# A change to a kernel

A Trainium2 kernel in raw Bass. Each change is traced through the code before it is run; then its result is given, and at the end why.

## The inputs

From the reference program:

~~~python
D_MODEL = 2048
BATCH = 1
SEQ = 256
DEPTH = 2
CHUNK = 64
EPS = 1e-6
A_BLOCK = 128
A_GROUPS = 4
A_WIDTH = D_MODEL // 2
A_GROUP_DIM = A_WIDTH // A_GROUPS
B_WINDOWS = (2, 4, 8, 16)
B_GROUPS = len(B_WINDOWS)
B_WIDTH = D_MODEL // 2
B_GROUP_DIM = B_WIDTH // B_GROUPS
EVEN_IN = 2 * A_WIDTH + B_WIDTH
EVEN_MIX = A_WIDTH + B_WIDTH
C_HEADS = 16
C_HEAD_DIM = 128
C_WIDTH = C_HEADS * C_HEAD_DIM
Q_BLOCK = 128
ODD_IN = 3 * C_WIDTH + C_HEADS
D_FF = 5632
CONV_WIDTH = 3
N_EVEN = (DEPTH + 1) // 2
N_ODD = DEPTH // 2
kernel_name = 'hybrid_gmlp_pool_fox_encoder'
_drawn_inputs = setup_inputs
def setup_inputs(seed: int = 0) -> dict:
    key = jax.random.key(seed)
    ks = jax.random.split(key, 20)
    f32 = jnp.float32
    def nrm(k, shape, scale):
        return jax.random.normal(k, shape, f32) * scale
    return {
        'x': nrm(ks[0], (BATCH, SEQ, D_MODEL), 1.0),
        'norm_mix_g': 1.0 + nrm(ks[1], (DEPTH, D_MODEL), 0.05),
        'norm_ffn_g': 1.0 + nrm(ks[2], (DEPTH, D_MODEL), 0.05),
        'final_norm_g': 1.0 + nrm(ks[3], (D_MODEL,), 0.05),
        'w_in_even': nrm(ks[4], (N_EVEN, D_MODEL, EVEN_IN), D_MODEL ** -0.5),
        'ln_v_g': 1.0 + nrm(ks[5], (N_EVEN, A_GROUPS, A_GROUP_DIM), 0.05),
        'ln_v_b': nrm(ks[6], (N_EVEN, A_GROUPS, A_GROUP_DIM), 0.02),
        'w_spatial': nrm(ks[7], (N_EVEN, A_GROUPS, A_BLOCK, A_BLOCK), A_BLOCK ** -0.5),
        'b_spatial': 1.0 + nrm(ks[8], (N_EVEN, A_GROUPS, A_BLOCK), 0.1),
        'w_pool': nrm(ks[9], (N_EVEN, B_GROUPS, B_GROUP_DIM, B_GROUP_DIM), B_GROUP_DIM ** -0.5),
        'pool_scale': 1.0 + nrm(ks[10], (N_EVEN, B_WIDTH), 0.1),
        'w_out_even': nrm(ks[11], (N_EVEN, EVEN_MIX, D_MODEL), EVEN_MIX ** -0.5),
        'w_in_odd': nrm(ks[12], (N_ODD, D_MODEL, ODD_IN), D_MODEL ** -0.5),
        'b_forget': jax.random.uniform(ks[13], (N_ODD, C_HEADS), f32, 1.0, 5.0),
        'w_out_odd': nrm(ks[14], (N_ODD, C_WIDTH, D_MODEL), C_WIDTH ** -0.5),
        'w_up': nrm(ks[15], (DEPTH, D_MODEL, 2 * D_FF), D_MODEL ** -0.5),
        'conv_w': nrm(ks[16], (DEPTH, CONV_WIDTH, 2 * D_FF), CONV_WIDTH ** -0.5),
        'conv_b': nrm(ks[17], (DEPTH, 2 * D_FF), 0.02),
        'w_down': nrm(ks[18], (DEPTH, D_FF, D_MODEL), D_FF ** -0.5),
    }
def setup_inputs(seed=0):
    import zlib
    import numpy as np
    out = dict(_drawn_inputs(seed))
    spreads = {}
    factors = {'ln_v_g': 3.074, 'ln_v_b': 7.312, 'conv_b': 3.409}
    for name, (base, spread) in spreads.items():
        noise = np.random.default_rng([zlib.crc32(name.encode()), seed]).standard_normal(out[name].shape)
        drawn = base * np.exp(spread * noise) if base else spread * noise
        out[name] = __import__('jax').numpy.asarray(drawn.astype(out[name].dtype))
    for name, factor in factors.items():
        out[name] = (out[name] * factor).astype(out[name].dtype)
    return out
~~~

## The kernel

This version passes the check below. Parts that the changes do not touch are left out, as marked.

~~~python
from contextlib import ExitStack
import concourse.bass as bass
from concourse import mybir
ALU = mybir.AluOpType
ACT = mybir.ActivationFunctionType
F32 = mybir.dt.float32
F32R = mybir.dt.float32r
AX_X = mybir.AxisListType.X
P = 128
RING = 4
LEAD = 3
PIECE = 2048
KC = 16
TOK = 256
# ... lines 15 to 20 left out
def build(nc, x_in, norm_mix_g, norm_ffn_g, final_norm_g, w_in_even, ln_v_g, ln_v_b, w_spatial,
# ... lines 22 to 25 left out
    HEADS = b_forget.shape[1]
# ... lines 27 to 62 left out
    with ExitStack() as ctx:
        def sb(name, shape, dt=F32):
            return ctx.enter_context(nc.sbuf_tensor(name, shape, dt))
        def sem(name):
            return ctx.enter_context(nc.semaphore(name))
        psT = ctx.enter_context(nc.psum_tensor("ps_turned", [P, 4, 512], F32))
        psA = ctx.enter_context(nc.psum_tensor("ps_straight", [P, 4, 512], F32))
        x = sb("x", [P, 2, D])
        H = sb("h_split", [P, KC, 2 * TOK], F32R)
        Y = sb("y_split", [P, KC, 2 * TOK], F32R)
        raw = sb("w_raw", [P, RING, PIECE])
        wh = sb("w_high", [P, RING, PIECE], F32R)
        wl = sb("w_low", [P, RING, PIECE], F32R)
# ... lines 76 to 82 left out
        small = sb("small", [P, 160])
        causal = sb("causal", [P, P])
        work = sb("work", [P, 5760])
        ssq = small[:, 0:8].rearrange("p (t n) -> p t n", t=2)
        ms, sd, rr, nt = (small[:, 8 + 2 * i:10 + 2 * i] for i in range(4))
        rstd = small[:, 16:18]
        vsum, vmu, vsq, vvar, vsd, vrr, vnt = (small[:, 24 + 8 * i:32 + 8 * i] for i in range(7))
        rmax, nmax, rsum, rinv = (small[:, 80 + 2 * i:82 + 2 * i] for i in range(4))
        cq = small[:, 88:120].rearrange("p (t h) -> p t h", t=2)
        inv_count = small[:, 120:136]
        both_parts = small[0:2 * HEADS, 136:136 + HEADS]
        spare = work[:, 3584:4096].rearrange("p (m t) -> p m t", m=2)
        z = work[:, 0:2048].rearrange("p (t d) -> p t d", t=2)
        rows = work[0:88, 5184:5312]
        conv_rows = work[0:2 * FT, 2048:3072].rearrange("p (l j c) -> p l j c", l=2, j=4)
        WT = work[:, 2048:2560].rearrange("p (g t) -> p g t", g=AG)
        WTsum = work[:, 2560:3072].rearrange("p (g t) -> p g t", g=AG)
        bs = work[:, 3072:3584].rearrange("p (g t) -> p g t", g=AG)
        pp, pa, pb = (work[:, 4096 + 544 * i:4640 + 544 * i].rearrange("p (m t) -> p m t", m=2) for i in range(3))
# ... lines 102 to 121 left out
        final_g = work[:, 0:2048]
        scaled = raw[:, 0:2, :]
        s_raw = [sem(f"raw_landed{i}") for i in range(RING)]
        s_x = [sem(f"x_landed{i}") for i in range(4)]
        s_gains = sem("mixer_gains_landed")
        s_rows = sem("rows_landed")
        s_conv = sem("conv_rows_landed")
        s_sp = sem("spatial_landed")
        s_bs = sem("spatial_bias_landed")
        s_wf = sem("forget_weights_landed")
        s_fg = sem("final_gain_landed")
# ... lines 133 to 141 stand in the diff
        s_vec = sem("vectors_turned")
        s_cols = sem("columns_ready")
        s_spT = sem("spatial_turned")
        s_WT = sem("spatial_weights_ready")
        s_wsum = sem("spatial_sums_done")
# ... lines 147 to 149 left out
        s_turn_hi = sem("turned_high")
        s_turned = sem("h_ready")
# ... lines 152 to 208 left out
        s_last = sem("last_sums_done")
        s_xlast = sem("last_sums_added")
        s_sqlast = sem("last_squares_summed")
# ... lines 212 to 216 left out
        s_out = sem("out_stored")
        s_vc = sem("vector_chain")
        s_ac = sem("scalar_chain")
        def quad(w, q, c):
            return w[:, 4 * q:4 * q + 4, 512 * c:512 * c + 512]
# ... lines 222 to 227 stand in the diff
        @block.sync
        def _(sp):
            def load(c, src, r=0):
                if not (isinstance(r, int) and c < RING):
                    sp.wait_ge(s_low, at(c - RING + 1, 12, r))
                kk = src.shape[1]
                sp.dma_start(raw[:, c % RING, :].rearrange("p (k n) -> p k n", k=kk), src)\
                    .then_inc(s_raw[c % RING], 16)
            for c in range(2):
                for q in range(4):
                    if c == 0 and q == 0:
# ... lines 239 to 246 stand in the diff
                        sp.dma_start(x[:, :, 512 * q:512 * q + 512], X_IN[:, :, 512 * q:512 * q + 512])\
                            .then_inc(s_x[q], 16)
                    load(N_V0 + 4 * c + q, quad(W_IN0, q, 2 + c))
                if c == 0:
                    sp.dma_start(rows[32:64, :], norm_ffn_g.rearrange("l (m p) -> (l m) p", p=P)).then_inc(s_rows, 16)
                    sp.dma_start(rows[64:72, :], pool_scale[0].rearrange("(m p) -> m p", p=P)).then_inc(s_rows, 16)
                    sp.dma_start(rows[72:80, :], ln_v_g[0].rearrange("g (m p) -> (g m) p", p=P)).then_inc(s_rows, 16)
                    sp.dma_start(rows[80:88, :], ln_v_b[0].rearrange("g (m p) -> (g m) p", p=P)).then_inc(s_rows, 16)
                    for l in range(2):
                        sp.dma_start(conv_rows[:, l, 0:3, :], conv_w[l].rearrange("j (m p) -> m j p", p=P)).then_inc(s_conv, 16)
                        sp.dma_start(conv_rows[:, l, 3, :], conv_b[l].rearrange("(m p) -> m p", p=P)).then_inc(s_conv, 16)
                    sp.dma_start(w_sp, w_spatial[0].rearrange("g t s -> t g s")).then_inc(s_sp, 16)
                    sp.dma_start(bs, b_spatial[0:1, :, :].to_broadcast([P, AG, P])).then_inc(s_bs, 16)
# ... lines 260 to 267 left out
            for n, (c, q) in enumerate(OUT0_ORDER):
                load(N_OUT0 + n, quad(W_OUT0, q, c))
            def load_ffn(l):
                B = N_FFN[l]
                def panels(c, g, pair, r=0):
                    for j, first in enumerate((0, FF)):
                        for k in range(2):
                            col = value(sp, at(512 * g + 256 * pair + first, 512, r))
                            load(c + 2 * j + k, W_UP[l][:, 8 * k:8 * k + 8, bass.ds(col, 256)], r)
                def down(c, g, r=0):
                    row = value(sp, at(4 * g, 4, r))
# ... lines 279 to 284 left out
                with sp.Fori(0, NG - 2) as r:
# ... lines 286 to 293 left out
            def load_heads(r):
                first = N_MIX1 - 12
                col = value(sp, at(2 * D - 512, 512, r))
                for q in range(4):
                    load(first + q, W_IN1[:, 4 * q:4 * q + 4, bass.ds(col, 512)], r)
                for pair in range(2):
                    for j in range(2):
                        col = value(sp, at(256 * pair + D * j - 512, 512, r))
                        for k in range(2):
                            load(first + 4 + 4 * pair + 2 * j + k, W_IN1[:, 8 * k:8 * k + 8, bass.ds(col, 256)], r)
            with sp.Fori(1, 5) as r:
                load_heads(r)
            for n, (c, q) in enumerate(OUT1_ORDER):
                load(N_OUT1 + n, quad(W_OUT1, q, c))
            load_ffn(1)
            for t in range(2):
                for h in range(2):
                    sp.wait_ge(s_fin0, 2 * t + h + 1)
                    sp.dma_start(OUT[:, t, 640 * h:640 * h + 640], scaled[:, t, 640 * h:640 * h + 640]).then_inc(s_out, 16)
            sp.wait_ge(s_out, 96)
        @block.gpsimd
        def _(pool):
# ... lines 316 to 338 left out
            def bias_tile(m, r=0):
# ... lines 340 to 346 left out
                for h in range(2):
                    ins = pool.tensor_tensor(diagonal[:, h], diagonal[:, h], causal[:, :].unsqueeze(1).to_broadcast([P, 2, P]), ALU.add)
# ... lines 349 to 353 left out
        def _(a):
            def fenced(ins, s, count):
                ins.then_inc(s, 1)
                a.wait_ge(s, count)
            chain = [0]
            def link(ins):
                chain[0] += 1
                fenced(ins, s_ac, chain[0])
            def high(c, r=0):
# ... lines 363 to 365 left out
                a.wait_ge(s_raw[s], at(16 * (c // RING + 1), 16 * 12 // RING, r))
                if not (isinstance(r, int) and c < RING):
                    a.wait_ge(s_used, at(c - RING + 1, 12, r))
                a.activation(wh[:, s, :], raw[:, s, :], ACT.Copy).then_inc(s_high, 1)
            def copy_low_half(q, slot, c, r=0, bank=None):
# ... lines 371 to 374 left out
                src = psT[:, 2 * slot:2 * slot + 2, TOK:] if bank is None else psA[:, bank:bank + 2, TOK:]
                fenced(a.activation(spare, src, ACT.Copy), s_spare, at(q + 1, 4, r))
            def squares(s, n):
# ... lines 378 to 385 left out
                for t in range(2):
                    ins = a.activation(spare.rearrange("p m t -> p (m t)"), x[:, t, 512 * n:512 * n + 512], ACT.Square,
                                       accum_out=ssq[:, t, n:n + 1])
                    if t == 0:
                        link(ins)
                fenced(ins, s_sq, 4 * s + n + 1)
            def turned_high(s, n):
                if s == 0 and n == 0:
                    a.wait_ge(s_turn_a, 1)
                else:
# ... lines 396 to 405 stand in the diff
                a.wait_ge(s_ms, s + 1)
                fenced(a.activation(sd, ms, ACT.Sqrt), s_sd, s + 1)
            a.dma_start(rows[0:32, :], norm_mix_g.rearrange("l (m p) -> (l m) p", p=P)).then_inc(s_gains, 16)
            a.wait_ge(s_const, 3)
            link(a.activation(small[:, 136:152], ones[:, 0:16], ACT.Square))
# ... lines 411 to 417 stand in the diff
                if n < LEAD:
                    high(n)
            def gelu_v(c):
                a.wait_ge(s_used, N_V0 + 4 * c + 4)
                if c == 0:
                    a.wait_ge(s_diag, 1)
                for t in range(2):
                    for g in range(2):
                        i = 4 * t + 2 * c + g
                        ins = a.activation(z[:, t, 512 * c + GD * g:512 * c + GD * g + GD],
                                           psA[:, 2 * c + t, GD * g:GD * g + GD], ACT.Gelu,
                                           scale=rstd[:, t:t + 1], accum_out=vsum[:, i:i + 1])
                fenced(ins, s_z, c + 1)
            def z_squares(t):
                a.wait_ge(s_mu, 1)
                for g in range(AG):
                    i = 4 * t + g
                    ins = a.activation(pb[:, 0, 0:GD], z[:, t, GD * g:GD * g + GD], ACT.Square,
                                       bias=vmu[:, i:i + 1], accum_out=vsq[:, i:i + 1])
                    if g < AG - 1:
                        link(ins)
                fenced(ins, s_zsq, t + 1)
            def pooled_high(j):
                a.wait_ge(s_p, j + 1)
                fenced(a.activation(Y[:, 2 * j:2 * j + 2, 0:TOK], pa[:, :, 16:], ACT.Copy), s_phi, j + 1)
            def yb_high(j):
                a.wait_ge(s_added, Q_WPOOL + j + 1)
                for m in range(2):
                    i = 2 * j + m
                    ins = a.activation(Y[:, 8 + i, 0:TOK], wp_sum[j % 2][:, m, :], ACT.Copy, scale=cols[:, 64 + i:65 + i])
# ... lines 448 to 451 left out
            def ya_high(j):
# ... lines 453 to 455 left out
                fenced(a.activation(Y[:, 2 * j:2 * j + 2, 0:TOK], ub, ACT.Copy), s_yahi, j + 1)
            for n in range(N_OUT0 + 16):
# ... lines 458 to 480 left out
                if n in (N_WPOOL - 1, N_WPOOL):
                    for j in (0, 1) if n < N_WPOOL else (2, 3):
                        if j < 3:
                            a.wait_ge(s_wp, j + 1)
                        copy_low_half(Q_WPOOL + j, 0, n if j == 3 else None, bank=2 * (j % 2))
# ... lines 486 to 516 left out
            def ffn(l):
# ... lines 518 to 553 left out
                for k in range(16):
# ... lines 555 to 580 left out
                    if k == 10 and l == 1:
                        a.wait_ge(s_actlo, 4 * NG)
                        a.dma_start(final_g, final_norm_g.unsqueeze(0).to_broadcast([P, D])).then_inc(s_fg, 16)
# ... lines 584 to 588 left out
            def head_exp(hh, r=0):
                a.wait_ge(s_mx, at(hh + 1, 4, r))
                a.activation(probs[:, 0:P], probs[:, 0:P], ACT.Exp, bias=nmax[:, 0:1], accum_out=rsum[:, 0:1])
                fenced(a.activation(probs[:, P:3 * P], probs[:, P:3 * P], ACT.Exp, bias=nmax[:, 1:2],
                                    accum_out=rsum[:, 1:2]), s_exp, at(hh + 1, 4, r))
            def head_probsT(hh, bank, r=0):
# ... lines 595 to 597 left out
                fenced(a.activation(probsT, bank[:, 0:3 * P], ACT.Copy), s_ptc, at(hh + 1, 4, r))
            def head_high(hh, bank, r=0):
                a.wait_ge(s_att, at(hh + 1, 4, r))
                fenced(a.activation(Y[:, bass.ds(at(hh, 4, r), 1), 0:TOK].rearrange("p a t -> p (a t)"), bank[:, 0:TOK],
                                    ACT.Copy), s_atthi, at(hh + 1, 4, r))
            def heads_of_group(first, r=0):
                c = N_MIX1 + 12 * first
                for k in range(12):
# ... lines 606 to 611 left out
                    if first == 0 and k == 2:
                        a.wait_ge(s_f, 1)
                        fenced(a.activation(fT, psA[0:2 * HEADS, 2, :], ACT.Copy), s_fT, 1)
                    if first == 0 and k == 3:
                        a.wait_ge(s_fl, 1)
                        link(a.activation(fe, fe, ACT.Exp))
                        fenced(a.activation(fe, fe, ACT.Ln, bias=1.0), s_fe, 1)
                    if first and k in (0, 2, 4):
                        head_probsT(hh - 3 + k // 2, psA[:, 3, :], r)
                    if first and k in (1, 3, 5):
                        head_high(hh - 3 + k // 2, psA[:, 3, :], r)
                    if k == 10:
                        head_probsT(hh, psA[:, 3, :], r)
                    if k == 11:
                        head_high(hh, psA[:, 3, :], r)
                    high(c + k + LEAD, r)
                    if k == 5:
# ... lines 629 to 633 left out
                        for t in range(2):
                            ins = a.activation(v[:, t, :], psA[:, t, :], ACT.Copy, scale=rstd[:, t:t + 1])
# ... lines 636 to 646 left out
            OB, PB, O14 = psT[:, 3, :], psT[:, 3, :], psT[:, 1, :]
            for k in range(16):
                if k == 0:
                    head_probsT(13, psA[:, 3, :])
# ... lines 651 to 657 left out
                    turned_high(3, {8: 0, 9: 1, 13: 2}[k])
                high(N_OUT1 + k + LEAD)
                if k in (1, 3):
                    head_exp(14 + k // 2)
                if k in (7, 8, 12):
                    squares(3, {7: 0, 8: 1, 12: 2}[k])
            ffn(1)
            def last_square(t, n):
                i = 4 * t + n
                a.wait_ge(s_xlast, i + 1)
                fenced(a.activation(spare.rearrange("p m t -> p (m t)"), x[:, t, 512 * n:512 * n + 512], ACT.Square,
                                    accum_out=ssq[:, t, n:n + 1]), s_sqlast, i + 1)
            def last_root(t):
                a.wait_ge(s_mslast, t + 1)
                fenced(a.activation(sd[:, t:t + 1], ms[:, t:t + 1], ACT.Sqrt), s_sdlast, t + 1)
            def finish(t):
                a.wait_ge(s_final, t + 1)
                fenced(a.activation(scaled[:, t, 1280:D], scaled[:, t, 1280:D], ACT.Copy, scale=rstd[:, t:t + 1]),
                       s_fin1, t + 1)
                a.dma_start(OUT[:, t, 1280:D], scaled[:, t, 1280:D]).then_inc(s_out, 16)
# ... lines 678 to 687 left out
        def _(ve):
            def fenced(ins, s, count):
                ins.then_inc(s, 1)
                ve.wait_ge(s, count)
            chain = {"n": 0, "r": 0, "step": 0}
            def link(ins):
                chain["n"] += 1
                fenced(ins, s_vc, at(chain["n"], chain["step"], chain["r"]))
            def low(c, r=0):
# ... lines 697 to 699 left out
                ve.wait_ge(s_high, at(c + 1, 12, r))
                if not (isinstance(r, int) and c < RING):
                    ve.wait_ge(s_used, at(c - RING + 1, 12, r))
                ve.tensor_tensor(wl[:, s, :], raw[:, s, :], wh[:, s, :].bitcast(F32), ALU.subtract).then_inc(s_low, 1)
            def add_halves(to, q, slot, r=0, bank=None):
                ve.wait_ge(s_spare, at(q + 1, 4, r))
                src = psT[:, 2 * slot:2 * slot + 2, 0:TOK] if bank is None else psA[:, bank:bank + 2, 0:TOK]
                fenced(ve.tensor_tensor(to, src, spare, ALU.add), s_added, at(q + 1, 4, r))
            def per_token(ap, factor):
                return ve.tensor_tensor(ap, ap, factor.unsqueeze(1).to_broadcast([P, 2, TOK]), ALU.mult)
            def split_low(y, src, high_done, count, signal):
                ve.wait_ge(high_done, count)
                fenced(ve.tensor_tensor(Y[:, y:y + 2, TOK:], src, Y[:, y:y + 2, 0:TOK].bitcast(F32), ALU.subtract),
                       signal, count)
# ... lines 714 to 729 stand in the diff
                for t in range(2):
                    xc = x[:, t, 512 * n:512 * n + 512]
                    ins = ve.tensor_tensor(xc, xc, psA[:, 2 * (i % 2) + t, :], ALU.add)
                fenced(ins, s_xadd, at(i + 1, 4, r))
            def mean_square(s):
                ve.wait_ge(s_sq, 4 * s + 4)
                link(ve.tensor_reduce(ms, ssq, AX_X, ALU.add))
                fenced(ve.tensor_scalar(ms, ms, 1.0 / D, EPS, ALU.mult, ALU.add), s_ms, s + 1)
            def refined_rsqrt(out_, var, root_, y, t, last=None, count=1):
                link(ve.reciprocal(y, root_))
                link(ve.tensor_tensor(t, y, y, ALU.mult))
                link(ve.tensor_tensor(t, t, var, ALU.mult))
                link(ve.tensor_scalar(t, t, -0.5, 1.5, ALU.mult, ALU.add))
                ins = ve.tensor_tensor(out_, y, t, ALU.mult)
                if last is None:
                    link(ins)
                else:
                    fenced(ins, last, count)
            def spread_rstd(s):
                ve.wait_ge(s_sd, s + 1)
                refined_rsqrt(rstd, ms, sd, rr, nt)
                for t in range(2):
                    ins = ve.tensor_scalar(diag[:, t, :], ident[:, :], rstd[:, t:t + 1], None, ALU.mult)
                fenced(ins, s_diag, s + 1)
            def take_rstd(s):
                ve.wait_ge(s_bc, s + 1)
                bank = psA[:, 3, :] if s else psT[:, 1, :]
                fenced(ve.tensor_copy(rstdT[:, :], bank[:, 0:TOK]), s_rstd, s + 1)
            ve.wait_ge(s_vec, 1)
            fenced(ve.tensor_copy(cols[:, 0:32], psA[:, 2, 0:32]), s_cols, 1)
# ... lines 760 to 763 left out
            def spatial_weights():
                for l in range(2):
                    ve.wait_ge(s_vec, l + 2)
                    if l == 0:
                        link(ve.tensor_copy(cols[:, 32:88], psT[:, 2, 8 * FT + 32:8 * FT + 88]))
                    link(ve.tensor_copy(taps[:, l, :, :], psT[:, 2 + l, 0:4 * 2 * FT].rearrange("p (j m) -> p j m", j=4)))
                ve.wait_ge(s_spT, 1)
                link(ve.tensor_copy(WT, psT[:, 0, :].rearrange("p (g t) -> p g t", g=AG)))
                fenced(ve.memset(WT[64:P, :, 0:64], 0.0), s_WT, 1)
            ve.wait_ge(s_const, 4)
            def pool_windows(j):
                W = 2 << j
                add_halves(pp[:, :, 16:], Q_POOL + j, j % 2)
                link(per_token(pp[:, :, 16:], rstdT[:, :]))
                src, bufs = pp, [pb, pa] if j % 2 else [pa, pb]
                if j > 0:
                    ve.wait_ge(s_phi, j)
                for i in range(j + 1):
                    sh, dst = 1 << i, bufs[i % 2]
                    lo = 2 * sh if i < j else 16
                    link(ve.tensor_tensor(dst[:, :, lo:], src[:, :, lo:], src[:, :, lo - sh:272 - sh], ALU.add))
                    src = dst
                assert src is pa
                link(ve.tensor_tensor(pb[:, :, 16:15 + W], pa[:, :, 16:15 + W],
                                      inv_count[:, 0:W - 1].unsqueeze(1).to_broadcast([P, 2, W - 1]), ALU.mult))
                link(ve.scalar_tensor_tensor(out=pa[:, :, 16:], in0=pa[:, :, 16:], scalar=1.0 / W, in1=pp[:, :, 16:],
                                             op0=ALU.mult, op1=ALU.subtract))
                fenced(ve.tensor_tensor(pa[:, :, 16:15 + W], pb[:, :, 16:15 + W], pp[:, :, 16:15 + W], ALU.subtract),
                       s_p, j + 1)
            def yb_low(j):
                ve.wait_ge(s_ybhi, j + 1)
                for m in range(2):
                    i = 2 * j + m
                    ins = ve.scalar_tensor_tensor(out=Y[:, 8 + i, TOK:], in0=wp_sum[j % 2][:, m, :], scalar=cols[:, 64 + i:65 + i],
                                                  in1=Y[:, 8 + i, 0:TOK].bitcast(F32), op0=ALU.mult, op1=ALU.subtract)
# ... lines 799 to 990 left out
            def head_probs(hh, r=0):
                ve.wait_ge(s_exp, at(hh + 1, 4, r))
                link(ve.reciprocal(rinv, rsum))
                ve.tensor_scalar(probs[:, 0:P], probs[:, 0:P], rinv[:, 0:1], None, ALU.mult)
                fenced(ve.tensor_scalar(probs[:, P:3 * P], probs[:, P:3 * P], rinv[:, 1:2], None, ALU.mult),
                       s_pr, at(hh + 1, 4, r))
            def head_low(hh, bank, r=0):
                ve.wait_ge(s_atthi, at(hh + 1, 4, r))
                y = bass.ds(at(hh, 4, r), 1)
                fenced(ve.tensor_tensor(Y[:, y, TOK:].rearrange("p a t -> p (a t)"), bank[:, 0:TOK],
                                        Y[:, y, 0:TOK].rearrange("p a t -> p (a t)").bitcast(F32), ALU.subtract),
                       s_attlo, at(hh + 1, 4, r))
            def heads_of_group(first, r=0):
                c, hh = N_MIX1 + 12 * first, 4 * first
                for k in range(12):
# ... lines 1006 to 1010 left out
                    if first and k in (1, 3, 5):
                        head_low(hh - 3 + k // 2, psA[:, 3, :], r)
                    if first and k in (1, 3):
                        head_logits(hh - 2 + k // 2, psA[:, 2, :], r)
                        head_probs(hh - 2 + k // 2, r)
                    if k == 11:
                        head_low(hh, psA[:, 3, :], r)
                    if k in (9, 11):
                        head_logits(hh + (k - 9) // 2, psA[:, 2, :], r)
                        head_probs(hh + (k - 9) // 2, r)
                    low(c + k + LEAD, r)
                    if first == 0 and k == 1:
                        take_rstd(2)
                        link(ve.tensor_scalar(q_rstdT, rstdT[:, :], float(P) ** -0.5, None, ALU.mult))
                    if first == 0 and k == 2:
                        ve.wait_ge(s_ft, 1)
                        for t in range(2):
                            link(ve.scalar_tensor_tensor(out=fl[:, t, :], in0=psA[:, 2, 16 * t:16 * t + 16],
                                                         scalar=rstd[:, t:t + 1], in1=bf, op0=ALU.mult, op1=ALU.add))
                        fenced(ve.scalar_tensor_tensor(out=fe, in0=fl, scalar=-1.0, in1=fl, op0=ALU.mult, op1=ALU.min),
# ... lines 1031 to 1035 left out
                    if first == 0 and k == 4:
                        ve.wait_ge(s_c, 1)
                        link(ve.tensor_copy(cq, psA[:, 2, 0:32].rearrange("p (t h) -> p t h", t=2)))
                        fenced(ve.tensor_scalar(cneg, psA[0:HEADS, 3, 0:TOK], -1.0, None, ALU.mult), s_cq, 1)
# ... lines 1040 to 1048 left out
            for k in range(16):
                if k == 1:
                    head_low(13, psT[:, 1, :])
                if k in (3, 5):
                    head_low(13 + k // 2, psT[:, 3, :])
                if k in (1, 3):
                    head_logits(14 + k // 2, psT[:, 2, :])
                    head_probs(14 + k // 2)
                if k in (8, 9, 13):
                    turned_low(3, {8: 0, 9: 1, 13: 2}[k])
                low(N_OUT1 + k + LEAD)
                if k in (6, 7, 11, 15):
                    c = {6: 0, 7: 1, 11: 2, 15: 3}[k]
                    add_to_x(A_OUT1 + c, c, N_OUT1 + k)
            ffn(1)
            def last_add(t, n):
                i = 4 * t + n
                ve.wait_ge(s_last, i + 1)
                xc = x[:, t, 512 * n:512 * n + 512]
                fenced(ve.tensor_tensor(xc, xc, (psT if t else psA)[:, n, :], ALU.add), s_xlast, i + 1)
                if i == 0:
                    ve.wait_ge(s_fg, 16)
                ins = ve.tensor_tensor(scaled[:, t, 512 * n:512 * n + 512], xc, final_g[:, 512 * n:512 * n + 512], ALU.mult)
                if n == 3:
                    link(ins)
            def last_mean_square(t):
                ve.wait_ge(s_sqlast, 4 * t + 4)
                link(ve.tensor_reduce(ms[:, t:t + 1], ssq[:, t, :], AX_X, ALU.add))
                fenced(ve.tensor_scalar(ms[:, t:t + 1], ms[:, t:t + 1], 1.0 / D, EPS, ALU.mult, ALU.add), s_mslast, t + 1)
            def finish(t):
                one = slice(t, t + 1)
                ve.wait_ge(s_sdlast, t + 1)
                refined_rsqrt(rstd[:, one], ms[:, one], sd[:, one], rr[:, one], nt[:, one], last=s_final, count=t + 1)
                for h in range(2):
                    part = scaled[:, t, 640 * h:640 * h + 640]
                    ve.tensor_scalar(part, part, rstd[:, one], None, ALU.mult).then_inc(s_fin0, 1)
            for n in range(4):
# ... lines 1086 to 1094 left out
        def _(pe):
            def turned_half(c, k, slot, acts, r=0):
                s = c % RING
                hi = wh[:, s, :].rearrange("p (k n) -> p k n", k=8)
                lo = wl[:, s, :].rearrange("p (k n) -> p k n", k=8)
                pe.wait_ge(s_high, at(c + 1, 12, r))
                for m in range(2):
                    for kk in range(8):
                        K = 8 * k + kk
                        pe.matmul(psT[:, 2 * slot + m, :], hi[:, kk, P * m:P * m + P], acts[:, K, :], start=(K == 0),
                                  stop=False, skip_group_check=True)
                pe.wait_ge(s_low, at(c + 1, 12, r))
                for m in range(2):
                    for kk in range(8):
                        K = 8 * k + kk
                        ins = pe.matmul(psT[:, 2 * slot + m, TOK:], lo[:, kk, P * m:P * m + P], acts[:, K, 0:TOK],
                                        start=False, stop=(K == KC - 1), skip_group_check=True)
                ins.then_inc(s_used, 1)
            def turned_panel(c, slot, acts, r=0):
                for k in range(2):
                    hi = wh[:, (c + k) % RING, :].rearrange("p (k n) -> p k n", k=8)
                    pe.wait_ge(s_high, at(c + k + 1, 12, r))
                    for m in range(2):
                        for kk in range(8):
                            K = 8 * k + kk
                            pe.matmul(psT[:, 2 * slot + m, :], hi[:, kk, P * m:P * m + P], acts[:, K, :],
                                      start=(K == 0), stop=False, skip_group_check=True)
                for k in range(2):
                    lo = wl[:, (c + k) % RING, :].rearrange("p (k n) -> p k n", k=8)
                    pe.wait_ge(s_low, at(c + k + 1, 12, r))
                    for m in range(2):
                        for kk in range(8):
                            K = 8 * k + kk
                            ins = pe.matmul(psT[:, 2 * slot + m, TOK:], lo[:, kk, P * m:P * m + P], acts[:, K, 0:TOK],
                                            start=False, stop=(K == KC - 1), skip_group_check=True)
                    ins.then_inc(s_used, 1)
            def straight_quad(c, slot, acts, k0, first, last, r=0):
                s = c % RING
                hi = wh[:, s, :].rearrange("p (k n) -> p k n", k=4)
                lo = wl[:, s, :].rearrange("p (k n) -> p k n", k=4)
                def product(t, kk, weights, al, begin, end):
                    a0 = P * t + (TOK if al else 0)
                    return pe.matmul(psA[:, 2 * slot + t, :], acts[:, k0 + kk, a0:a0 + P], weights[:, kk, :],
                                     start=begin, stop=end)
                pe.wait_ge(s_high, at(c + 1, 12, r))
# ... lines 1140 to 1144 left out
                for t in range(2):
                    for kk in range(4):
                        ins = product(t, kk, lo, False, False, last and kk == 3)
                ins.then_inc(s_used, 1)
            def transpose_x(s, n):
# ... lines 1150 to 1153 left out
                            pe.wait_ge(s_attlo, HEADS)
                else:
                    pe.wait_ge(s_turned, 4 * s + n - 1)
                if s:
                    pe.wait_ge(s_xadd, X_READY[s] + n + 1)
# ... lines 1159 to 1166 stand in the diff
                                           x[:, t, 512 * n + P * kk:512 * n + P * kk + P], ident[:, :])
                ins.then_inc(s_turn, 1)
            def spread(s):
                pe.wait_ge(s_diag, s + 1)
                bank = psA[:, 3, :] if s else psT[:, 1, :]
                for t in range(2):
                    ins = pe.matmul(bank[:, P * t:P * t + P], ones[:, :], diag[:, t, :], start=(t == 0), stop=True,
                                    skip_group_check=True)
                ins.then_inc(s_bc, 1)
            def warm(count):
                for _ in range(count):
                    pe.matmul(psA[:, 3, 0:P], ident[:, :], ones[:, :], start=True, stop=True)
            def first_quad():
                hi = wh[:, 0, :].rearrange("p (k n) -> p k n", k=4)
                lo = wl[:, 0, :].rearrange("p (k n) -> p k n", k=4)
                for kk in range(4):
# ... lines 1183 to 1191 stand in the diff
                            pe.matmul(psA[:, t, :], H[:, kk, al + P * t:al + P * t + P], hi[:, kk, :],
                                      start=(kk == 0 and al == 0), stop=False)
                pe.wait_ge(s_low, 1)
                for t in range(2):
                    for kk in range(4):
                        ins = pe.matmul(psA[:, t, :], H[:, kk, P * t:P * t + P], lo[:, kk, :], start=False, stop=False)
                ins.then_inc(s_used, 1)
            pe.wait_ge(s_const, 3)
            warm(6)
# ... lines 1201 to 1207 stand in the diff
                    if n == 0:
                        first_quad()
                    else:
                        if c == 0:
                            pe.wait_ge(s_turned, q + 1)
# ... lines 1213 to 1215 left out
                    if n == 3:
                        pe.wait_ge(s_rows, 16 * 4)
                        pe.transpose(psT[:, 2, 8 * FT:8 * FT + 88], rows, ident[0:88, 0:88])
                        pe.wait_ge(s_conv, 16 * 4)
                        for l in range(2):
                            for j in range(4):
                                ins = pe.transpose(psT[:, 2 + l, 2 * FT * j:2 * FT * j + 2 * FT], conv_rows[:, l, j, :],
# ... lines 1223 to 1225 left out
                        for g in range(AG):
                            ins = pe.transpose(psT[:, 0, P * g:P * g + P], w_sp[:, g, :], ident[:, :])
# ... lines 1228 to 1230 left out
                    if n == 6:
                        pe.wait_ge(s_WT, 1)
                        pe.matmul(psT[:, 0, :], ones[:, :], WT.rearrange("p g t -> p (g t)"), start=True, stop=True)\
# ... lines 1234 to 1240 left out
            def pool_product(g):
                s = N_WPOOL % RING
                hi = wh[:, s, :].rearrange("p (k n) -> p k n", k=8)
                lo = wl[:, s, :].rearrange("p (k n) -> p k n", k=8)
# ... lines 1245 to 1250 left out
                for m in range(2):
                    bank = psA[:, 2 * (g % 2) + m, :]
                    for kk in range(2):
                        K = 2 * g + kk
                        pe.matmul(bank, hi[:, K, P * m:P * m + P], Y[:, K, :], start=(kk == 0), stop=False,
                                  skip_group_check=True)
                        ins = pe.matmul(bank[:, TOK:], lo[:, K, P * m:P * m + P], Y[:, K, 0:TOK], start=False,
                                        stop=(kk == 1), skip_group_check=True)
                ins.then_inc(s_wp if g < 3 else s_used, 1)
            for j in range(4):
# ... lines 1261 to 1267 left out
                if j == 1:
                    pe.wait_ge(s_zn, 1)
                    pe.wait_ge(s_added, Q_WPOOL + 4)
                    for g in range(AG):
                        for m in range(2):
                            for b in range(2):
                                c0 = TOK * m + P * b
                                ins = pe.matmul(psA[:, g, c0:c0 + P], z[:, b, GD * g + P * m:GD * g + P * m + P],
                                                WT[:, g, :], start=(c0 == 0), stop=True, skip_group_check=True)
                    ins.then_inc(s_gate, 1)
            for n, (c, q) in enumerate(OUT0_ORDER):
# ... lines 1279 to 1284 left out
                straight_quad(N_OUT0 + n, c % 2, Y, 4 * q, n % 4 == 0, n % 4 == 3)
# ... lines 1286 to 1292 left out
            def down(l, g, c, r=0, frm=0, transposes=False):
# ... lines 1294 to 1297 left out
                for n in range(4):
                    i = A_FFN[l] + 4 * g + n
                    pe.wait_ge(s_xadd, at(i - 1, 4, r))
                    straight_quad(c + n, n % 2, Y, 4 * frm, True, True, r)
                    if transposes and n >= 1:
                        transpose_x(2, n - 1)
            def last_down(c):
                pe.wait_ge(s_actlo, 4 * NG)
                pe.wait_ge(s_added, Q_FFN[1] + 4 * NG)
                for t in range(2):
                    for n in range(4):
                        if t == 0 and n % 2 == 0:
                            pe.wait_ge(s_xadd, A_FFN[1] + 4 * (NG - 2) + 3 + n // 2)
                        bank, s = (psT if t else psA)[:, n, :], (c + n) % RING
                        hi = wh[:, s, :].rearrange("p (k n) -> p k n", k=4)
                        lo = wl[:, s, :].rearrange("p (k n) -> p k n", k=4)
                        if t == 0:
                            pe.wait_ge(s_high, c + n + 1)
                        for kk in range(4):
                            a0 = P * t
                            pe.matmul(bank, Y[:, 4 + kk, a0:a0 + P], hi[:, kk, :], start=(kk == 0), stop=False)
                            pe.matmul(bank, Y[:, 4 + kk, TOK + a0:TOK + a0 + P], hi[:, kk, :], start=False, stop=False)
                        if t == 0:
                            pe.wait_ge(s_low, c + n + 1)
                        for kk in range(4):
                            ins = pe.matmul(bank, Y[:, 4 + kk, P * t:P * t + P], lo[:, kk, :], start=False, stop=(kk == 3))
                        ins.then_inc(s_last, 1)
            def ffn(l):
                B, s = N_FFN[l], 1 + 2 * l
                pe.wait_ge(s_turned, 4 * s + 3)
                turned_half(B, 0, 0, H)
                transpose_x(s, 3)
                turned_half(B + 1, 0, 1, H)
                pe.wait_ge(s_turned, 4 * s + 4)
                turned_half(B + 2, 1, 0, H)
                spread(s)
# ... lines 1334 to 1351 left out
            def scores(hh, bank, group, r=0):
# ... lines 1353 to 1360 left out
                pe.matmul(bank[:, 0:P], qT[:, m, 0:P], kT[:, m, 0:P], start=True, stop=True, skip_group_check=True)
                pe.matmul(bank[:, P:3 * P], qT[:, m, P:TOK], kT[:, m, :], start=False, stop=True,
                          skip_group_check=True).then_inc(s_sc, 1)
            def turn_probs(hh, bank, r=0):
# ... lines 1365 to 1367 left out
                for b in range(3):
                    ins = pe.transpose(bank[:, P * b:P * b + P], probs[:, P * b:P * b + P], ident[:, :])
                ins.then_inc(s_pt, 1)
            def attend(hh, bank, group, r=0):
# ... lines 1372 to 1374 left out
                pe.matmul(bank[:, 0:TOK], v[:, 0, f:f + P], probsT[:, 0:TOK], start=True, stop=False,
                          skip_group_check=True)
                pe.matmul(bank[:, P:TOK], v[:, 1, f:f + P], probsT[:, TOK:3 * P], start=False, stop=True,
                          skip_group_check=True).then_inc(s_att, 1)
            def forget_sums():
                pe.wait_ge(s_wfs, 2)
                pe.wait_ge(s_turned, 12)
                for k in range(KC):
                    ins = pe.matmul(psA[0:2 * HEADS, 2, :], wf_split[:, k, :], H[:, k, :], start=(k == 0),
                                    stop=(k == KC - 1))
                ins.then_inc(s_f, 1)
            def turn_forget_sums():
                pe.wait_ge(s_fT, 1)
                pe.wait_ge(s_wfs, 3)
                for t in range(2):
                    for part in range(2):
                        c0 = TOK * part + P * t
                        ins = pe.matmul(psA[:, 2, HEADS * t:HEADS * t + HEADS], fT[:, c0:c0 + P],
                                        both_parts, start=(part == 0), stop=(part == 1),
                                        skip_group_check=True)
                ins.then_inc(s_ft, 1)
            def cumulate():
                pe.wait_ge(s_lf, 1)
                pe.wait_ge(s_const, 6)
                c0, c1 = psA[:, 2, 0:HEADS], psA[:, 2, HEADS:2 * HEADS]
# ... lines 1400 to 1407 left out
            def heads_of_group(first, r=0):
                c, hh = N_MIX1 + 12 * first, 4 * first
                for k in range(12):
                    if k < 4:
                        if first == 0:
                            pe.wait_ge(s_turned, 8 + k + 1)
# ... lines 1414 to 1418 left out
                    else:
                        j = (k - 4) // 2
                        q = Q_MIX1 + 4 * first + j
                        if k % 2 == 0:
                            if first or j >= 2:
                                pe.wait_ge(s_added, at(q - 1, 4, r))
                            else:
                                pe.wait_ge(s_turned, 12)
# ... lines 1427 to 1492 left out
~~~

## The check

Each version is built for the chip and then run in the instruction-level simulator with its race detector on. The run must end, and the outputs must be finite and agree with the reference within bounds. A version can fail by a data race, a semaphore race, a deadlock, NaN or inf, wrong values, a read of memory that it has not written, or a refusal by the build. The simulator fills memory that was never written with NaN and refuses most reads of bytes that still belong to an earlier tile. The race detector takes semaphore waits and drains, with what follows from them, as order. Queue order serves between TensorE's matmuls and transposes, except in the row-tile case below; on another engine it does not order a compute instruction's write after an earlier compute instruction's read, whatever the distance. It also counts as data races, when nothing orders them, two engines on one PSUM bank and 32-partition quadrant, reads included; two matmuls from different row tiles of one tiling mode into one bank and quadrant; and two Pool instructions in which different Q7 cores both read or both write the same 16 partitions, the cores being counted from each operand's start partition. A wait on an engine's compute instruction covers its earlier compute instructions. Most reads of SBUF or PSUM bytes last written under another tensor's name are refused, padding included.

## Change 1, to the kernel above

~~~diff
--- before.py
+++ after.py
@@ -133,9 +133,11 @@
         s_high = sem("high_ready")
         s_x_a = sem("first_half_of_x_chunk0_landed")
         s_raw_a = sem("first_half_of_piece0_landed")
-        s_high_a = sem("first_half_of_piece0_high")
-        s_turn_a = sem("first_half_of_chunk0_turned")
-        s_turned_a = sem("first_half_of_chunk0_h_ready")
+        s_high_a = sem("first_quarter_of_piece0_high")
+        s_high_b = sem("middle_quarters_of_piece0_high")
+        s_turn_a = sem("first_quarters_of_chunk0_turned")
+        s_turn_hi_a = sem("first_quarter_of_chunk0_high")
+        s_turned_a = sem("first_quarters_of_chunk0_h_ready")
         s_low = sem("low_ready")
         s_used = sem("piece_used")
         s_const = sem("constants_ready")
@@ -222,6 +224,8 @@
         def half(w, k, c):
             return w[:, 8 * k:8 * k + 8, c:c + 256]
         def turned_bank(s, n, kk):
+            if s == 0 and n == 0:
+                return psT[:, kk, 0:TOK]
             ps, b = (psA, 0) if n == 3 and s in (1, 3) else (psT, 2 * (n % 2))
             return ps[:, b + kk // 2, TOK * (kk % 2):TOK * (kk % 2) + TOK]
         block = ctx.enter_context(nc.Block())
@@ -239,8 +243,8 @@
                         piece0 = raw[:, 0, :].rearrange("p (k n) -> p k n", k=4)
                         src = quad(W_IN0, 0, 2)
                         sp.dma_start(x[:, :, 0:256], X_IN[:, :, 0:256]).then_inc(s_x_a, 16)
+                        sp.dma_start(piece0[:, 0:2, :], src[:, 0:2, :]).then_inc(s_raw_a, 16)
                         sp.dma_start(x[:, :, 256:512], X_IN[:, :, 256:512]).then_inc(s_x[0], 16)
-                        sp.dma_start(piece0[:, 0:2, :], src[:, 0:2, :]).then_inc(s_raw_a, 16)
                         sp.dma_start(piece0[:, 2:4, :], src[:, 2:4, :]).then_inc(s_raw[0], 16)
                         continue
                     if c == 0:
@@ -396,10 +400,16 @@
                     a.wait_ge(s_turn, 4 * s + n + 1)
                 for kk in range(4):
                     k = 4 * n + kk
+                    if s == 0 and n == 0 and kk == 1:
+                        a.wait_ge(s_turn_a, 2)
                     if s == 0 and n == 0 and kk == 2:
+                        a.wait_ge(s_raw_a, 16)
+                        a.activation(wh[:, 0, 0:512], raw[:, 0, 0:512], ACT.Copy).then_inc(s_high_a, 1)
                         a.wait_ge(s_turn, 1)
                     ins = a.activation(H[:, k, 0:TOK], turned_bank(s, n, kk),
                                        ACT.Copy, scale=cols[:, GAIN[s] + k:GAIN[s] + k + 1])
+                    if s == 0 and n == 0 and kk == 0:
+                        ins.then_inc(s_turn_hi_a, 1)
                     if kk % 2:
                         fenced(ins, s_turn_hi, 8 * s + 2 * n + kk // 2 + 1)
             def root(s):
@@ -411,7 +421,7 @@
             a.wait_ge(s_cols, 1)
             turned_high(0, 0)
             a.wait_ge(s_raw[0], 16)
-            a.activation(wh[:, 0, PIECE // 2:], raw[:, 0, PIECE // 2:], ACT.Copy).then_inc(s_high, 1)
+            a.activation(wh[:, 0, 1536:], raw[:, 0, 1536:], ACT.Copy).then_inc(s_high, 1)
             squares(0, 0)
             for n in range(1, 4):
                 turned_high(0, n)
@@ -714,16 +724,24 @@
             def turned_low(s, n):
                 for kk in range(4):
                     k = 4 * n + kk
-                    if kk % 2 == 0:
+                    if s == 0 and n == 0 and kk < 2:
+                        if kk == 0:
+                            ve.wait_ge(s_turn_hi_a, 1)
+                        else:
+                            ve.wait_ge(s_turn_hi, 1)
+                    elif kk % 2 == 0:
                         ve.wait_ge(s_turn_hi, 8 * s + 2 * n + kk // 2 + 1)
                     ins = ve.scalar_tensor_tensor(
                         out=H[:, k, TOK:], in0=turned_bank(s, n, kk),
                         scalar=cols[:, GAIN[s] + k:GAIN[s] + k + 1], in1=H[:, k, 0:TOK].bitcast(F32),
                         op0=ALU.mult, op1=ALU.subtract)
+                    if s == 0 and n == 0 and kk < 2:
+                        ins.then_inc(s_turned_a, 1)
                     if s == 0 and n == 0 and kk == 1:
-                        ins.then_inc(s_turned_a, 1)
                         ve.wait_ge(s_raw_a, 16)
-                        fenced(ve.tensor_copy(wh[:, 0, 0:PIECE // 2], raw[:, 0, 0:PIECE // 2]), s_high_a, 1)
+                        fenced(ve.tensor_copy(wh[:, 0, 512:1024], raw[:, 0, 512:1024]), s_high_b, 1)
+                        ve.wait_ge(s_raw[0], 16)
+                        fenced(ve.tensor_copy(wh[:, 0, 1024:1536], raw[:, 0, 1024:1536]), s_high_b, 2)
                 fenced(ins, s_turned, 4 * s + n + 1)
             def add_to_x(i, n, c, r=0):
                 ve.wait_ge(s_used, at(c + 1, 12, r))
@@ -1159,8 +1177,10 @@
                 else:
                     pe.wait_ge(s_x_a if n == 0 else s_x[n], 16)
                 for kk in range(4):
+                    if s == 0 and n == 0 and kk in (1, 2):
+                        ins.then_inc(s_turn_a, 1)
                     if s == 0 and n == 0 and kk == 2:
-                        ins.then_inc(s_turn_a, 1)
+                        warm(6)
                         pe.wait_ge(s_x[0], 16)
                     for t in range(2):
                         ins = pe.transpose(turned_bank(s, n, kk)[:, P * t:P * t + P],
@@ -1183,9 +1203,14 @@
                     if kk == 0:
                         pe.wait_ge(s_turned_a, 1)
                         pe.wait_ge(s_high_a, 1)
+                    if kk == 1:
+                        pe.wait_ge(s_turned_a, 2)
+                        pe.wait_ge(s_high_b, 1)
                     if kk == 2:
+                        pe.wait_ge(s_turned, 1)
+                        pe.wait_ge(s_high_b, 2)
+                    if kk == 3:
                         transpose_x(0, 1)
-                        pe.wait_ge(s_turned, 1)
                         pe.wait_ge(s_high, 1)
                     for t in range(2):
                         for al in (0, TOK):
@@ -1201,7 +1226,6 @@
             pe.wait_ge(s_gains, 16)
             pe.transpose(psA[:, 2, 0:32], rows[0:32, :], ident[0:32, 0:32]).then_inc(s_vec, 1)
             transpose_x(0, 0)
-            warm(5)
             for c in range(2):
                 for q in range(4):
                     n = N_V0 + 4 * c + q
~~~

### Trace

1. The hunks, in order.
- Semaphores: adds `s_high_b` and `s_turn_hi_a`; renames three.
- `turned_bank`: for s=0, n=0 the output moves to `psT[:, kk, 0:TOK]`, banks 0..3, one per kk. Before, it used banks 0 and 1.
- Sync queue: the `s_raw_a` DMA is issued before the `s_x[0]` DMA.
- ACT `turned_high(0,0)`: waits `s_turn_a>=2` at kk=1; at kk=2 waits `s_raw_a` and copies `wh[:,0,0:512]` (inc `s_high_a`); kk=0 increments `s_turn_hi_a`.
- ACT: the later copy shrinks to `wh[:,0,1536:]` (inc `s_high`).
- DVE `turned_low(0,0)`: per-kk waits; `s_turned_a` incremented at kk=0 and kk=1; copies `wh[:,0,512:1024]` and `[1024:1536]` (`s_high_b` 1, 2).
- PE `transpose_x(0,0)`: `s_turn_a` incremented at kk=1 and kk=2; `warm(6)` inserted at kk=2.
- PE `first_quad`: new waits per kk; `transpose_x(0,1)` moves from kk=2 to kk=3.
- `warm(5)` removed; it held no waits.

2. PE `transpose_x(0,0)` by hand. kk=0 writes psT bank 0, columns 0:128 and 128:256. At kk=1 the last kk=0 transpose gets `s_turn_a` to 1, then bank 1 is written. At kk=2 the last kk=1 transpose gets `s_turn_a` to 2, then `warm(6)` writes psA bank 3, then `wait_ge(s_x[0], 16)`, then bank 2. kk=3 writes bank 3, and its last transpose takes `s_turn` to 1. `ins` is defined at kk=1, because kk=0 set it. `warm` does not rebind `ins`. kk=0 and kk=1 read x columns 0:256, covered by `s_x_a`; kk=2 and kk=3 read 256:512, covered by `s_x[0]`. Each DMA has its own semaphore, so the reorder on the sync queue changes no count.

3. ACT reads against PE writes, per bank. kk=0 reads bank 0 after `s_turn_a>=1`; PE is then on bank 1 or later. kk=1 reads bank 1 after `s_turn_a>=2`. kk=2 and kk=3 read banks 2 and 3 after `s_turn>=1`. Each read follows the last PE write of its bank in this call. `warm(6)` writes psA bank 3. DVE's `tensor_copy(cols[:, 0:32], psA[:, 2, 0:32])` reads bank 2, a different bank.

4. Can ACT and DVE meet on one bank? The Trainium skill, page "PSUM — Partial Sum Buffer", states that two engines on one bank and quadrant collide even when both only read. DVE kk=0 waits `s_turn_hi_a>=1`, which is ACT's kk=0 read of bank 0, and ACT does not return to bank 0 in this call. DVE kk=1 waits `s_turn_hi>=1`, the fenced ACT kk=1 instruction (count 0+0+0+1=1). DVE kk=2 waits `8*0+0+1+1=2`, the fenced ACT kk=3 instruction, which covers kk=2 as well. DVE kk=3 follows that wait. The same waits order the reads of `H[:, k, 0:TOK]`, and through ACT they carry PE's writes. No pair overlaps.

5. Does the new use of banks 2 and 3 clash with `transpose_x(0,1)`? `turned_bank(0,1,kk)` gives b=2: kk=0,1 write bank 2 and kk=2,3 write bank 3. These are banks that ACT and DVE now read for n=0. In the new `first_quad`, kk=2 runs `pe.wait_ge(s_turned, 1)` and `transpose_x(0, 1)` comes at kk=3. `s_turned` reaches 1 on the last DVE instruction of `turned_low(0,0)`, the kk=3 read of bank 3, which covers DVE's earlier reads. That instruction follows `s_turn_hi>=2`, so ACT's reads of banks 0..3 are covered too. The move below that wait closes the clash.

6. `transpose_x(0,2)` writes banks 0 and 1 after `wait_ge(s_turned, 4*s+n-1)`, which is 1 if that branch is taken. The branch condition is in lines left out. PE has passed `s_turned>=1` in `first_quad` in any case. The later psT users at n==3 (`rows` and `conv_rows` into banks 2 and 3, `w_sp` into bank 0) also come after it on PE.

7. Who writes `wh[:,0,:]`, and what does PE wait for? `hi[:, kk, :]` is columns 512kk..512kk+512.
- kk=0, 0:512: ACT, `s_high_a>=1`.
- kk=1, 512:1024: DVE, `s_high_b>=1`.
- kk=2, 1024:1536: DVE, `s_high_b>=2`.
- kk=3, 1536:2048: ACT, `s_high>=1`.
The four ranges tile 2048 with no overlap. The sources match their DMAs: `piece0[:, 0:2, :]` is raw 0:1024 on `s_raw_a`, waited by ACT and DVE; `piece0[:, 2:4, :]` is 1024:2048 on `s_raw[0]`, waited by DVE before its second copy and by ACT before its copy. A float32r output from ACT Copy is the form of `high`, and from DVE `tensor_copy` it is the form of the replaced line; both are SBUF to SBUF, 4-byte elements, aligned.

8. H for `first_quad`. kk=0 reads `H[:,0]` after `s_turned_a>=1`, DVE's kk=0 write, which follows ACT's high half. kk=1 waits `s_turned_a>=2`. kk=2 and kk=3 follow `s_turned>=1`. All four are ordered.

9. `low(0)` on DVE reads all of `raw[:,0,:]` and `wh[:,0,:]` after `s_high>=1`. That increment is on ACT's 1536: copy, and a wait on it covers ACT's earlier 0:512 copy. DVE's own two copies are fenced on `s_high_b`. The call site of `low(0)` is in lines left out. The next load into raw slot 0 (c=4) waits `s_low>=1`, which follows all four copies. `high(4)` waits `s_used>=1` before it overwrites `wh` slot 0.

10. Semaphore races. `s_turn_a` has two increments from PE, `s_turned_a` two from DVE and `s_high_b` two from DVE; each has a single engine as producer. The Trainium skill, page "PSUM — Partial Sum Buffer", states that matmuls complete in program order and that the Vector queue is strict FIFO. The first increment on each is attached to the instruction the count-1 wait needs. Each instruction carries one increment: ACT kk=0 has only `s_turn_hi_a`, since `kk % 2` is 0, and DVE kk=3 has only `s_turned`. The totals of `s_high`, `s_turn`, `s_turn_hi` and `s_turned` are unchanged.

11. Deadlock. The later move of `transpose_x(0,1)` makes `s_turn>=2` depend on `s_turned>=1` and `s_high_b>=2`. DVE reaches both inside `turned_low(0,0)`, needing `s_turn_hi_a`, `s_turn_hi` 1 and 2, `s_raw_a` and `s_raw[0]`. ACT gives those needing `s_cols`, `s_turn_a`, `s_raw_a` and `s_turn>=1`, all produced before `first_quad`. `s_high>=1` comes from ACT before `squares(0,0)` and before `turned_high(0,1)`. The four DMAs are issued with no wait. The call site of `turned_low(0,0)` on DVE is in lines left out; the printed wait ahead of it is on `s_vec>=1`. No cycle appears.

12. Values and written-bits. The banks hold transposes only, which overwrite their own columns, and ACT and DVE read exactly `0:TOK`, both halves written by t=0 and t=1. `first_quad` opens psA banks 0 and 1 with `start=(kk == 0 and al == 0)`; the transposes and `warm` touch other banks, so the open groups keep their bits. The arithmetic is unchanged.

13. Weighing. No step found a fault. The riskiest new access is `transpose_x(0,1)` writing psT banks 2 and 3, which chunk 0 now occupies; `pe.wait_ge(s_turned, 1)` at kk=2 of `first_quad` closes it. The residual risk is the build's semaphore count with two more names, whose total is not printed. The forecast is a pass.

Verdict before the run: it passes the check (chance of passing: 88 in 100).

### Result

The version passed the check. It also gave the right result on a Trainium2 chip.

## Why change 1 passed

A near version failed with a data race:

~~~text
PsumBankConflict: PSUM bank conflict (core 0): Activation READ(ps_turned) and the earlier PE WRITE(ps_turned) both use PSUM bank 0, partitions 0-31, and nothing orders them: the earlier instruction is PE instruction #11 and engine Activation is only synchronized with PE instructions through #9.
Prior Instruction I-4606 :  PE Matmult out=[dt.float32@ps_turned_set+384:[[2048, 128], [1, 128]]] in=[dt.float32@ident_set:[[128, 128], [1, 128]], dt.float32@x_set+2176:[[4096, 128], [1, 128]]] start_tensor_calc=True stop_tensor_calc=True is_transpose=True tile_size=(128, 128) tile_position=(0, 0)  update:S[first_quarters_of_chunk0_turned]++1
[cut]
~~~

From that version to this one (the hunks that bear on the fault; 4 others are left out):

~~~diff
--- before.py
+++ after.py
@@ -228,4 +225,6 @@
             return w[:, 8 * k:8 * k + 8, c:c + 256]
         def turned_bank(s, n, kk):
+            if s == 0 and n == 0:
+                return psT[:, kk, 0:TOK]
             ps, b = (psA, 0) if n == 3 and s in (1, 3) else (psT, 2 * (n % 2))
             return ps[:, b + kk // 2, TOK * (kk % 2):TOK * (kk % 2) + TOK]
~~~

The change releases ScalarE one transpose pair earlier: `a.wait_ge(s_turn_a, 1)` is now met by the last kk=0 transpose, while TensorE goes straight on to kk=1. The deciding rule is in the Trainium skill, page "PSUM — Partial Sum Buffer": two engines on one bank and 32-partition quadrant collide even at different addresses, so the guard goes by bank. The new branch `return psT[:, kk, 0:TOK]` puts each kk of chunk 0 in its own bank, so ScalarE reads bank 0 while TensorE writes bank 1.

The near version lacks that branch. Its general form gives bank `kk // 2` = 0 for both kk=0 and kk=1. The message's write is at `ps_turned_set+384`, which is 256 + 128, from `x_set+2176`, which is 2048 + 128: kk=1, t=1, and it carries the `first_quarters_of_chunk0_turned` increment. ScalarE is synchronized only through #9, two instructions earlier, which fits the last kk=0 transpose. The reader is likely the kk=0 `a.activation(H[:, k, 0:TOK], ...)`; the message is cut before naming it. Message and skill page agree.

The general form also stood in the kernel before the change. There the only `s_turn_a` increment came after kk=1, when bank 0 was finished. The branch extends chunk 0 to banks 2 and 3, where kk=2 and kk=3 now land; `pe.wait_ge(s_turned, 1)` ahead of `transpose_x(0, 1)` guards that.

The trace in hindsight. The forecast was right. Step 3 decided it: "kk=0 reads bank 0 after `s_turn_a>=1`; PE is then on bank 1 or later", which holds only through the new `turned_bank` branch. Step 5 closed the reuse of banks 2 and 3. Step 13 named `transpose_x(0,1)` as the riskiest access; the near version failed on the step 3 access. Steps 6, 9 and 11 rested in part on left-out lines: the branch condition, the call site of `low(0)`, and VectorE's call site of `turned_low(0,0)`. Step 12 took transposes as overwriting without a cited rule. The successful build settles the doubt about two more semaphores, and the completed run settles step 11.

To carry over. When a wait on PSUM results is made finer so that a reader starts earlier, check which bank the next TensorE write targets: unless TensorE first waits for that reader, it must differ from the bank being read, or lie in another 32-partition quadrant, whatever the columns. If the fix spreads results over more banks, check the next writer of each added bank.
